# A change to a kernel

A Trainium2 kernel in Tile. Each change is traced through the code before it is run; then its result is given, and at the end why.

## The inputs

From the reference program:

~~~python
D_MODEL = 1024
BATCH = 1
SEQ = 1024
DEPTH = 1
N_MIXERS = 3
CONF_CONV_WIDTH = 31
POOL_WINDOWS = (2, 4, 8, 16)
POOL_GROUPS = len(POOL_WINDOWS)
POOL_GROUP_DIM = D_MODEL // POOL_GROUPS
SHORT_CONV_WIDTH = 3
FFN_CONV_WIDTH = 3
D_FF = 2816
RMS_EPS = 1e-6
LN_EPS = 1e-5
N_A = (DEPTH + N_MIXERS - 1) // N_MIXERS
N_B = (DEPTH + N_MIXERS - 2) // N_MIXERS
N_C = (DEPTH + N_MIXERS - 3) // N_MIXERS
GRID_W = 64
CTX_LEN = 256
D_HYENA = 512
HYENA_ORDER = 2
FILTER_EMB = 33
FILTER_WIDTH = 64
FILTER_TARGET = 1e-2
FAST_DECAY_PCT = 0.3
SLOW_DECAY_PCT = 1.5
N_HEADS = 4
HEAD_DIM = 64
D_ATTN = N_HEADS * 2 * HEAD_DIM
ROPE_BASE = 10000.0
Q_BLOCK = 128
D_FF_2 = ((8 * D_MODEL + 3 * 256 - 1) // (3 * 256)) * 256
EPS = 1e-6
OFF_Q = (HYENA_ORDER + 1) * D_HYENA
OFF_K = OFF_Q + D_ATTN
OFF_V = OFF_K + D_ATTN
OFF_G = OFF_V + D_ATTN
N_COLS = OFF_G + 2 * D_MODEL
_drawn_inputs = setup_inputs
def setup_inputs(seed=0):
    out = dict(first_inputs(seed))
    for name, value in second_inputs(seed + 1).items():
        if name != "x":
            out[name + "_2"] = value
    return out
def setup_inputs(seed=0):
    import zlib
    import numpy as np
    out = dict(_drawn_inputs(seed))
    spreads = {}
    factors = {'norm_pre_mix': 3.341,
     'norm_post_mix': 3.104,
     'norm_post_ffn': 3.889,
     'a_pw1_b': 7.538,
     'a_dw_b': 4.524,
     'a_ln_g': 2.956,
     'a_ln_b': 8.0,
     'a_pw2_b': 4.796,
     'f_dw_b': 6.905,
     'b_ada_2': 3.563,
     'g_mix_pre_2': 2.903,
     'g_mix_post_2': 4.299,
     'g_ffn_pre_2': 2.918,
     'g_ffn_post_2': 4.327,
     'hy_conv_b_2': 8.0,
     'hy_f_freq_2': 8.0,
     'lambda_q1_2': 4.681,
     'lambda_k1_2': 55.733,
     'att_subln_g_2': 36.738,
     'lambda_q2_2': 8.0,
     'lambda_k2_2': 8.0}
    for name, (base, spread) in spreads.items():
        noise = np.random.default_rng([zlib.crc32(name.encode()), seed]).standard_normal(out[name].shape)
        drawn = base * np.exp(spread * noise) if base else spread * noise
        out[name] = __import__('jax').numpy.asarray(drawn.astype(out[name].dtype))
    for name, factor in factors.items():
        out[name] = (out[name] * factor).astype(out[name].dtype)
    return out
~~~

## The kernel

This version passes the check below. Parts that the changes do not touch are left out, as marked.

~~~python
import math
from contextlib import ExitStack
import numpy as np
import concourse.bass as bass
import concourse.tile as tile
from concourse import mybir
from concourse.masks import make_identity
F32 = mybir.dt.float32
F32R = mybir.dt.float32r
AF = mybir.ActivationFunctionType
ALU = mybir.AluOpType
AX = mybir.AxisListType
P = 128
T = 1024
HT = 512
NM = 8
HALVES = (slice(0, HT), slice(HT, T))
VEC_PARTS = [
    ("npre", 8), ("npost", 8), ("npre_f", 8), ("npost_f", 8),
    ("pw1_b", 16), ("dw_w", 248), ("dw_b", 8), ("ln_g", 8), ("ln_b", 8), ("pw2_b", 8),
    ("fdw_w", 132), ("fdw_b", 44),
    ("gmixpre", 8), ("gmixpost", 8), ("gffnpre", 8), ("gffnpost", 8),
# ... lines 23 to 25 left out
VOFF = {}
NV = 0
# ... lines 28 to 30 left out
class Net:
    def __init__(self, tc, a, out, stop=None, dbg=None):
        self.tc, self.nc, self.a, self.out = tc, tc.nc, a, out
        self.stop, self.dbg = stop, dbg or {}
    def pool(self, ctx, name, bufs=1, space=None, side=None):
        kw = {} if space is None else {"space": space}
        if side:
            kw["side"] = side
        if space is not bass.MemoryType.DRAM:
            kw["reuse_waits"] = "tile"
        return ctx.enter_context(self.tc.tile_pool(name=name, bufs=bufs, **kw))
    def dump(self, name, tiles, w=T):
        if name in self.dbg:
            for m, t in enumerate(tiles):
                if t.dtype == F32R:
                    t = t.bitcast(F32)
                self.nc.sync.dma_start(self.dbg[name][m], t[:, t.shape[-1] - w :])
    def vec(self, name, j=0, n=1):
        o = VOFF[name] + j
        return self.vecs[:, o : o + n]
    def weight(self, src, name, where=None):
        nc, r = self.nc, self.ring
        raw = r.tile([P, T], F32, tag="wr", name=f"wr_{name}", bufs=self.ring_raw)
        nc.sync.dma_start(raw, src)
        if where is None:
            hi = r.tile([P, T], F32R, tag="wh", name=f"wh_{name}", bufs=self.ring_n)
            lo = r.tile([P, T], F32R, tag="wl", name=f"wl_{name}", bufs=self.ring_n)
        else:
            hi, lo = where(f"wh_{name}", F32R), where(f"wl_{name}", F32R)
        nc.scalar.copy(hi, raw)
        nc.gpsimd.tensor_tensor(out=lo, in0=raw, in1=hi.bitcast(F32), op=ALU.subtract)
        return hi, lo
    def mm3(self, ps, lh, ll, rh, rl, first, last):
        mm = self.nc.tensor.matmul
        mm(ps, lh, rh, start=first, stop=False)
        mm(ps, lh, rl, start=False, stop=False)
        mm(ps, ll, rh, start=False, stop=last)
    def gemm(self, ps, w, rhs, nk=8, koff=0):
        wh, wl = w
        for k in range(nk):
            c = slice((koff + k) * P, (koff + k + 1) * P)
            self.mm3(ps, wh[:, c], wl[:, c], rhs[0][k], rhs[1][k], k == 0, k == nk - 1)
    def sumsq(self, aps, name):
        nc = self.nc
        acc = self.small.tile([P, HT], F32, tag="ssq", name=f"ssq_{name}", bufs=2)
        for m, ap in enumerate(aps):
            if m == 0:
                nc.scalar.activation(acc, ap, AF.Square)
            else:
                sq = self.small.tile([P, HT], F32, tag="sq", name=f"sq_{name}_{m}", bufs=2)
                nc.scalar.activation(sq, ap, AF.Square)
                nc.vector.tensor_tensor(out=acc, in0=acc, in1=sq, op=ALU.add)
        return acc
    def rstd(self, acc, eps, name, inv_n=None, w=HT):
        nc, nb = self.nc, w // P
        ps = self.psm.tile([P, HT], F32, tag="st", name=f"st_{name}", bufs=2)
        ones = self.ones_d if inv_n is None else inv_n
        for j in range(nb):
            nc.tensor.matmul(ps[:, j : j + 1], acc[:, j * P : (j + 1) * P], ones[:, 0:1], start=True, stop=True)
        r = self.small.tile([P, nb], F32, tag="rst", name=f"rst_{name}", bufs=2)
        nc.vector.tensor_scalar(out=r, in0=ps[:, 0:nb], scalar1=eps, scalar2=None, op0=ALU.add)
        r2 = self.small.tile([P, nb], F32, tag="rst2", name=f"rst2_{name}", bufs=2)
        nc.gpsimd.tensor_tensor(out=r2, in0=r, in1=self.mhalf[:, 0:nb], op=ALU.pow)
        return self.bcast(r2, nb, name)
    def bcast(self, r, nb, name):
        nc = self.nc
        dg = self.small.tile([P, nb, P], F32, tag="diag", name=f"dg_{name}", bufs=1)
        nc.vector.tensor_tensor(
            out=dg, in0=self.ident.unsqueeze(1).broadcast_to([P, nb, P]),
            in1=r.unsqueeze(2).broadcast_to([P, nb, P]), op=ALU.mult,
        )
        pb = self.psm.tile([P, HT], F32, tag="st", name=f"stb_{name}", bufs=2)
        nc.tensor.matmul(pb[:, : nb * P], self.ones, dg.rearrange("p a b -> p (a b)"), start=True, stop=True)
        return pb
    def split(self, hi, lo, src, sh, lo_eng=None):
        nc = self.nc
        if sh is None:
            nc.scalar.copy(hi, src)
            (lo_eng or nc.vector).tensor_tensor(out=lo, in0=src, in1=hi.bitcast(F32), op=ALU.subtract)
        else:
            nc.scalar.activation(hi, src, AF.Identity, bias=sh, scale=1.0)
            nc.vector.scalar_tensor_tensor(out=lo, in0=src, scalar=sh, in1=hi.bitcast(F32), op0=ALU.add, op1=ALU.subtract)
    def pre_norm(self, x, A, sh, hs, H, name, w=HT):
        nc = self.nc
        r = self.rstd(self.sumsq([t[:, hs] for t in x], name), 1e-6, name)
        for m in range(NM):
            v = self.small.tile([P, HT], F32, tag="nv", name=f"nv_{name}_{m}", bufs=3)
            nc.vector.scalar_tensor_tensor(out=v, in0=x[m][:, hs], scalar=A[:, m : m + 1], in1=r, op0=ALU.mult, op1=ALU.mult)
            self.split(H[0][m][:, hs], H[1][m][:, hs], v, sh[:, m : m + 1])
    def post_norm(self, y, x, G, hs, name):
        nc = self.nc
        r = self.rstd(self.sumsq([t[:, hs] for t in y], name), 1e-6, name)
        for m in range(NM):
            v = self.small.tile([P, HT], F32, tag="nv", name=f"pv_{name}_{m}", bufs=3)
            nc.vector.scalar_tensor_tensor(out=v, in0=y[m][:, hs], scalar=G[:, m : m + 1], in1=r, op0=ALU.mult, op1=ALU.mult)
            nc.vector.tensor_tensor(out=x[m][:, hs], in0=x[m][:, hs], in1=v, op=ALU.add)
    def new_h(self, name):
        hh = [self.hp.tile([P, T], F32R, tag="hh", name=f"hh_{name}_{m}", bufs=NM) for m in range(NM)]
        hl = [self.hp.tile([P, T], F32R, tag="hl", name=f"hl_{name}_{m}", bufs=NM) for m in range(NM)]
        return hh, hl
    def half(self, H, hs):
        return [t[:, hs] for t in H[0]], [t[:, hs] for t in H[1]]
    def cond(self, name, new=None):
        nc = self.nc
        t = new(f"c_{name}") if new else self.gv.tile([P, T], F32, tag=f"c_{name}", name=f"c_{name}")
        nc.sync.dma_start(t, self.a[name].unsqueeze(0).broadcast_to([P, T]))
        nc.scalar.activation(t, t, AF.Silu)
        return t
    def gemv(self, wname, dst, c, js):
        for j in js:
            w = self.gv.tile([P, T], F32, tag="gw", name=f"gw_{wname}_{j}", bufs=2)
            self.nc.sync.dma_start(w, self.a[wname][j])
            self.dot(w, w, c, dst[:, j : j + 1])
    def vadd(self, dst, a, b):
        self.nc.vector.tensor_tensor(out=dst, in0=a, in1=b, op=ALU.add)
    def gain(self, dst, sc, g):
        self.nc.vector.scalar_tensor_tensor(out=dst, in0=sc, scalar=1.0, in1=g, op0=ALU.add, op1=ALU.mult)
    def run(self):
        with ExitStack() as ctx:
# ... lines 150 to 155 left out
            with ExitStack() as c:
# ... lines 157 to 162 left out
                with ExitStack() as c1:
                    H = self.mixer1(c1)
                if self.stop == "mixer1":
                    return
                with ExitStack() as c1:
                    H = self.ffn1(c1, H)
# ... lines 169 to 178 left out
            with ExitStack() as c:
# ... lines 180 to 185 left out
                with ExitStack() as c1:
                    H = self.mixer2(c1)
# ... lines 188 to 191 left out
    def setup(self, ctx):
        nc = self.nc
        cp = self.cp = self.pool(ctx, "const")
        self.vecs = cp.tile([P, NV], F32, tag="vecs", name="vecs")
        nc.sync.dma_start(self.vecs, self.a["vecs"])
        self.ident = cp.tile([P, P], F32, tag="ident", name="ident")
        make_identity(nc, self.ident)
        self.ones = cp.tile([P, P], F32, tag="ones", name="ones")
        nc.vector.memset(self.ones, 1.0)
        self.ones_d = cp.tile([P, P], F32, tag="onesd", name="ones_d")
        nc.vector.memset(self.ones_d, 1.0 / T)
        self.ones_h = cp.tile([P, 1], F32, tag="onesh", name="ones_h")
        nc.vector.memset(self.ones_h, 1.0 / P)
        self.mhalf = cp.tile([P, 8], F32, tag="mhalf", name="mhalf")
        nc.vector.memset(self.mhalf, -0.5)
        self.mod = cp.tile([P, 48], F32, tag="mod", name="mod")
        self.ada = cp.tile([P, 48], F32, tag="ada", name="ada")
        self.adac = cp.tile([P, 16], F32, tag="adac", name="adac")
        self.der = cp.tile([P, 9 * 8], F32, tag="der", name="der")
        dp = self.pool(ctx, "dram", space=bass.MemoryType.DRAM)
        d = lambda name, shape: dp.tile(shape, F32, tag=name, name=name)
# ... lines 213 to 227 left out
    def dv(self, i):
        return self.der[:, 8 * i : 8 * i + 8]
    def mixer1(self, ctx):
# ... lines 231 to 234 left out
        x = [pa.tile([P, T], F32, tag="A", name=f"x_{m}", bufs=NM) for m in range(NM)]
# ... lines 236 to 242 left out
        H = self.new_h("h1")
        for hi, hs in enumerate(HALVES):
            self.pre_norm(x, self.dv(0), mod[:, 0:8], hs, H, f"n1{hi}")
        self.dump("h1h", H[0])
        self.dump("h1l", H[1])
        u = [pb.tile([P, 32 + T], F32, tag="B", name=f"u_{m}", bufs=NM) for m in range(NM)]
        cv = [pa.tile([P, T], F32, tag="A", name=f"cv_{m}", bufs=NM) for m in range(NM)]
        for m in range(NM):
            nc.gpsimd.memset(u[m][:, 0:32], 0.0)
            wg = self.weight(a["pw1"][8 + m], f"pw1g{m}")
            wa = self.weight(a["pw1"][m], f"pw1a{m}")
            pg = self.psg.tile([P, T], F32, tag="mm", name=f"pg_{m}", bufs=2)
            pA = self.psg.tile([P, T], F32, tag="mm", name=f"pA_{m}", bufs=2)
            sg = pb.tile([P, T], F32, tag="sg", name=f"sg_{m}", bufs=2)
            for hs in HALVES:
                self.gemm(pg[:, hs], wg, self.half(H, hs))
                nc.scalar.activation(sg[:, hs], pg[:, hs], AF.Sigmoid, bias=self.vec("pw1_b", 8 + m), scale=1.0)
            for hs in HALVES:
                self.gemm(pA[:, hs], wa, self.half(H, hs))
# ... lines 262 to 270 left out
        H = self.new_h("h2")
        for hi, hs in enumerate(HALVES):
            self.layer_norm(cv, hs, H, f"ln{hi}")
        self.dump("h2h", H[0])
# ... lines 275 to 279 left out
        y = [pb.tile([P, 32 + T], F32, tag="B", name=f"y_{m}", bufs=NM)[:, 0:T] for m in range(NM)]
        x = [pa.tile([P, T], F32, tag="A", name=f"xr_{m}", bufs=NM) for m in range(NM)]
        for m in range(NM):
            nc.sync.dma_start(x[m], a["xT"][m])
        for hi, hs in enumerate(HALVES):
            for m in range(NM):
                w = self.weight(a["pw2"][m], f"pw2_{hi}_{m}")
                ps = self.psg.tile([P, HT], F32, tag="dn", name=f"py_{hi}_{m}", bufs=2)
                self.gemm(ps, w, self.half(H, hs))
                nc.scalar.activation(y[m][:, hs], ps, AF.Identity, bias=self.vec("pw2_b", m), scale=1.0)
        self.dump("y1", y)
        H = self.new_h("h3")
        for hi, hs in enumerate(HALVES):
            self.post_norm(y, x, self.dv(1), hs, f"r1{hi}")
            self.pre_norm(x, self.dv(2), mod[:, 24:32], hs, H, f"n2{hi}")
# ... lines 295 to 298 left out
        return H
    def conv31(self, acc, u, m, hs):
        nc = self.nc
        w = lambda k: self.vec("dw_w", m * 31 + k)
        src = lambda k: u[:, 2 + k + hs.start : 2 + k + hs.stop]
        nc.vector.tensor_scalar(out=acc[:, hs], in0=src(30), scalar1=w(30), scalar2=self.vec("dw_b", m), op0=ALU.mult, op1=ALU.add)
        for k in range(30):
            nc.vector.scalar_tensor_tensor(out=acc[:, hs], in0=src(k), scalar=w(k), in1=acc[:, hs], op0=ALU.mult, op1=ALU.add)
    def layer_norm(self, cv, hs, H, name):
        nc = self.nc
        pm = self.psm.tile([P, HT], F32, tag="st", name=f"mu_{name}", bufs=2)
        for m in range(NM):
            nc.tensor.matmul(pm, self.ones_d, cv[m][:, hs], start=m == 0, stop=m == NM - 1)
        for m in range(NM):
            nc.vector.tensor_tensor(out=cv[m][:, hs], in0=cv[m][:, hs], in1=pm, op=ALU.subtract)
        r = self.rstd(self.sumsq([t[:, hs] for t in cv], name), 1e-5, name)
        for m in range(NM):
            v = self.small.tile([P, HT], F32, tag="nv", name=f"lv_{name}_{m}", bufs=3)
            nc.vector.scalar_tensor_tensor(out=v, in0=cv[m][:, hs], scalar=self.vec("ln_g", m), in1=r, op0=ALU.mult, op1=ALU.mult)
            s = self.small.tile([P, HT], F32, tag="nv", name=f"ls_{name}_{m}", bufs=3)
            nc.scalar.activation(s, v, AF.Silu, bias=self.vec("ln_b", m), scale=1.0)
            self.split(H[0][m][:, hs], H[1][m][:, hs], s, None)
    def down(self, grp, G, Y, first, last, name):
        nc = self.nc
        wd = [self.weight(self.a[name][i], f"{name}{i}") for i in grp]
        order = [(hs, m) for hs in HALVES for m in range(NM)] if last else [(hs, m) for m in range(NM) for hs in HALVES]
        for hs, m in order:
            ps = self.psg.tile([P, HT], F32, tag="dn", name=f"pd_{name}_{grp[0]}_{m}_{hs.start}", bufs=2)
            c = slice(m * P, (m + 1) * P)
            for n, i in enumerate(grp):
                gh, gl = G[i]
                self.mm3(ps, wd[n][0][:, c], wd[n][1][:, c], gh[:, hs], gl[:, hs], n == 0, n == len(grp) - 1)
            if first:
                nc.scalar.copy(Y[m][:, hs], ps)
            else:
                nc.vector.tensor_tensor(out=Y[m][:, hs], in0=Y[m][:, hs], in1=ps, op=ALU.add)
    def ffn(self, up, dn, nf, Y, n=2, hook=None):
        groups = [list(range(i, min(i + n, nf))) for i in range(0, nf, n)]
        G = {}
        for gi, grp in enumerate(groups):
            for i in grp:
                if i not in G:
                    G[i] = up(i)
            if gi + 1 < len(groups):
                j = groups[gi + 1][0]
                G[j] = up(j)
            self.down(grp, G, Y, gi == 0, gi == len(groups) - 1, dn)
            for i in grp:
                del G[i]
            if hook:
                hook(gi)
    def ffn1(self, ctx, H):
# ... lines 351 to 353 left out
        NT = 14
        Y = [yp.tile([P, T], F32, tag="Y", name=f"y2_{m}", bufs=NM) for m in range(NM)]
        c2, cc = (self.cond(n, lambda m: tp.tile([P, T], F32, tag="T", name=m, bufs=NT)) for n in ("c2", "cctx"))
        def up(i):
            v = []
            for kind in range(2):
                ch = i + 22 * kind
                w = self.weight(a["up1"][ch], f"up1_{ch}")
                ps = self.psg.tile([P, T], F32, tag="mm", name=f"pu_{ch}", bufs=2)
                for hs in HALVES:
                    self.gemm(ps[:, hs], w, self.half(H, hs))
                t = tp.tile([P, T], F32, tag="T", name=f"fv_{ch}", bufs=NT)
                wv = lambda k: self.vec("fdw_w", 3 * ch + k)
                nc.scalar.activation(t, ps, AF.Identity, bias=self.vec("fdw_b", ch), scale=wv(2))
                for k in (1, 0):
                    s = 2 - k
                    nc.vector.scalar_tensor_tensor(
                        out=t[:, s:], in0=ps[:, : T - s], scalar=wv(k), in1=t[:, s:], op0=ALU.mult, op1=ALU.add)
                v.append(t)
            nc.scalar.activation(v[0], v[0], AF.Silu)
            nc.vector.tensor_tensor(out=v[1], in0=v[0], in1=v[1], op=ALU.mult)
            gh = tp.tile([P, T], F32R, tag="T", name=f"fgh_{i}", bufs=NT)
            gl = tp.tile([P, T], F32R, tag="T", name=f"fgl_{i}", bufs=NT)
            self.split(gh, gl, v[1], None)
            return gh, gl
        def hook(gi):
            js = range(6 * gi, min(6 * gi + 6, 48))
            for j in js:
                w = tp.tile([P, T], F32, tag="T", name=f"gwa_{j}", bufs=NT)
                nc.sync.dma_start(w, a["ada_w"][j])
                if j < 16:
                    jk = tp.tile([P, T], F32, tag="T", name=f"gja_{j}", bufs=NT)
                    self.dot(jk, w, cc, self.adac[:, j : j + 1])
                self.dot(w, w, c2, self.ada[:, j : j + 1])
# ... lines 388 to 396 left out
        x = [tp.tile([P, T], F32, tag="T", name=f"x2_{m}", bufs=NT) for m in range(NM)]
# ... lines 398 to 400 left out
        H = self.new_h("h4")
        for hi, hs in enumerate(HALVES):
            self.post_norm(Y, x, self.dv(3), hs, f"r2{hi}")
            self.pre_norm(x, self.dv(4), ada[:, 0:8], hs, H, f"n3{hi}")
        for m in range(NM):
# ... lines 406 to 411 left out
    def ffn2(self, ctx, H):
# ... lines 413 to 415 left out
        NT = 10
        Y = [yp.tile([P, T], F32, tag="Y", name=f"y4_{m}", bufs=NM) for m in range(NM)]
        def up(i):
            wg = self.weight(a["gate2"][i], f"g2_{i}")
            pg = self.psg.tile([P, T], F32, tag="mm", name=f"pg2_{i}", bufs=2)
            t = tp.tile([P, T], F32, tag="T", name=f"s2_{i}", bufs=NT)
            gh = tp.tile([P, T], F32R, tag="T", name=f"g2h_{i}", bufs=NT)
            gl = tp.tile([P, T], F32R, tag="T", name=f"g2l_{i}", bufs=NT)
# ... lines 424 to 427 left out
            pu = self.psg.tile([P, T], F32, tag="mm", name=f"pu2_{i}", bufs=2)
# ... lines 429 to 434 left out
        x = [tp.tile([P, T], F32, tag="T", name=f"x4_{m}", bufs=NT) for m in range(NM)]
        for m in range(NM):
            nc.sync.dma_start(x[m], self.d_x3[m])
        for hi, hs in enumerate(HALVES):
            self.post_norm(Y, x, self.dv(8), hs, f"r4{hi}")
            for m in range(NM):
                nc.sync.dma_start(self.out[m][:, hs], x[m][:, hs])
        self.dump("y4", Y)
    def dot(self, junk, w, c, dst):
        self.nc.vector.tensor_tensor_reduce(
            out=junk, in0=w, in1=c, op0=ALU.mult, op1=ALU.add, scale=1.0, scalar=0.0, accum_out=dst)
    def const_r(self, pool, src, shape, tag, name, bufs=1):
        t = pool.tile(shape, F32R, tag=tag, name=name, bufs=bufs)
        self.nc.gpsimd.dma_start(t, src)
        return t
    def sin(self, pool, ps, bias, freq, outs, name):
        nc = self.nc
        C = 12582912.0
        s = pool.tile([P, T], F32, tag="sn", name=f"sn_{name}")
        k = pool.tile([P, T], F32, tag="snk", name=f"snk_{name}")
# ... lines 455 to 462 left out
    def filters(self, ctx):
# ... lines 464 to 466 left out
        w1 = fp.tile([66, P], F32, tag="w1", name="hw1")
        nc.sync.dma_start(w1, a["hw1"])
        z = fp.tile([66, T], F32, tag="z", name="hz")
        nc.sync.dma_start(z, a["k_z"])
        w2 = fp.tile([P, P], F32, tag="w2", name="hw2")
        nc.sync.dma_start(w2, a["hw2"])
        h1 = fp.tile([P, T], F32, tag="h1", name="hh1")
        p1 = ps.tile([P, T], F32, tag="ml", name="p1")
# ... lines 475 to 477 left out
        p2 = ps.tile([P, T], F32, tag="ml", name="p2")
        for hs in HALVES:
            nc.tensor.matmul(p2[:, hs], w2, h1[:, hs], start=True, stop=True)
        hd = [fp.tile([65, T], F32, tag=f"hd{d}", name=f"hd{d}") for d in range(2)]
        for d in range(2):
            nc.gpsimd.memset(hd[d][64:65, :], 1.0)
        self.sin(fp, p2, self.vec("hb2"), self.vec("hfreq"), [(hd[0][0:64], slice(0, 64)), (hd[1][0:64], slice(64, P))], "2")
        w3 = fp.tile([65, 2048], F32, tag="w3", name="hw3")
        nc.sync.dma_start(w3, a["hw3"])
        delta = fp.tile([P, 512], F32, tag="delta", name="delta")
        nc.sync.dma_start(delta, a["k_delta"].unsqueeze(0).broadcast_to([P, 512]))
        tneg = fp.tile([P, 16], F32, tag="tneg", name="tneg")
        nc.sync.dma_start(tneg, a["k_tneg"])
        db = fp.tile([1, 1024], F32, tag="db", name="db")
        nc.sync.dma_start(db, a["hdb"].unsqueeze(0))
        f1 = self.const_r(fp, a["k_f1"], [P, 8, P], "f1", "f1")
        for n in range(2):
            for g in range(8):
                parts = []
                for d in range(2):
                    pf = ps.tile([P, 512], F32, tag="pf", name=f"pf_{n}_{g}_{d}", bufs=2)
                    lh = hd[d].rearrange("p (r g) -> p g r", g=8)[:, g]
                    nc.tensor.matmul(pf, lh, w3[:, n * 1024 + d * 512 : n * 1024 + d * 512 + 512], start=True, stop=True)
                    dec = fp.tile([P, 512], F32, tag="dec", name=f"dec_{n}_{g}_{d}", bufs=2)
                    nc.scalar.activation(dec, delta, AF.Exp, scale=tneg[:, d * 8 + g : d * 8 + g + 1])
                    f = fp.tile([P, 512], F32, tag="f", name=f"f_{n}_{g}_{d}", bufs=2)
                    nc.vector.tensor_tensor(out=f, in0=pf, in1=dec, op=ALU.mult)
                    if g == 0 and d == 0:
                        nc.vector.tensor_tensor(out=f[0:1], in0=f[0:1], in1=db[:, n * 512 : n * 512 + 512], op=ALU.add)
                    hi = fp.tile([P, 512], F32R, tag="fhi", name=f"fhi_{n}_{g}_{d}", bufs=4)
                    lo = fp.tile([P, 512], F32R, tag="flo", name=f"flo_{n}_{g}_{d}", bufs=4)
                    self.split(hi, lo, f, None, nc.gpsimd)
                    parts.append((hi, lo))
                for ri in range(2):
                    pr = ps.tile([P, 512], F32, tag="pr", name=f"pr_{n}_{g}_{ri}", bufs=2)
                    for d in range(2):
                        self.mm3(pr, f1[:, 4 * d + 2 * ri], f1[:, 4 * d + 2 * ri + 1], parts[d][0], parts[d][1], d == 0, d == 1)
                    ev = fp.tile([P, 512], F32, tag="fev", name=f"fev_{n}_{g}_{ri}", bufs=3)
                    nc.scalar.copy(ev, pr)
                    nc.sync.dma_start(self.d_fs[n][ri, 8 * g : 8 * g + 8].rearrange("b j c -> (b j) c"), ev)
        for n in range(2):
            for j in range(16):
                hi, lo = self.spec_in(fp, self.d_fs[n], j, f"f{n}_{j}", nc.gpsimd)
                f2 = self.const_r(fp, a["k_fg"][j][:, 0:2], [P, 2, P], "f2", f"f2_{n}_{j}", 3)
                pr = ps.tile([P, 512], F32, tag="pr", name=f"pq_{n}_{j}", bufs=2)
                self.mm3(pr, f2[:, 0], f2[:, 1], hi, lo, True, True)
                ev = fp.tile([P, 512], F32, tag="fev", name=f"fe2_{n}_{j}", bufs=3)
                nc.scalar.copy(ev, pr)
                nc.sync.dma_start(self.d_f[n][:, j], ev)
    def spec_in(self, pool, src, j, name, eng=None):
        nc = self.nc
        raw = pool.tile([P, 512], F32, tag="xr", name=f"xr_{name}", bufs=3)
        nc.sync.dma_start(raw, src.rearrange("r b j c -> (r b) j c")[:, j])
        return self.split_new(pool, raw, "x", name, eng)
    def split_new(self, pool, raw, tag, name, eng=None, bufs=2):
        w = raw.shape[-1]
        hi = pool.tile([P, w], F32R, tag=f"{tag}h", name=f"{tag}h_{name}", bufs=bufs)
        lo = pool.tile([P, w], F32R, tag=f"{tag}l", name=f"{tag}l_{name}", bufs=bufs)
        self.split(hi, lo, raw, None, eng)
        return hi, lo
    def hyena(self, hp):
# ... lines 539 to 541 left out
        tile_ = lambda tag, name, bufs, dt=F32: hp.tile([P, 512], dt, tag=tag, name=name, bufs=bufs)
        bank = lambda name: self.psm.tile([P, 512], F32, tag="st", name=name, bufs=2)
# ... lines 544 to 547 left out
        def forward(n, g, z):
            for ri in range(2):
                pr = bank(f"ps1_{n}_{g}_{ri}")
                self.mm3(pr, f1[:, 2 * ri], f1[:, 2 * ri + 1], z[0], z[1], True, True)
                ev = tile_("ev", f"ev_{n}_{g}_{ri}", 2)
                nc.scalar.copy(ev, pr)
                nc.sync.dma_start(rows(self.d_s[n], ri, g), ev)
        def spec_a(n, j):
            r = raw(f"xr_{n}_{j}", flat(self.d_s[n])[:, j])
            k = self.const_r(hp, a["k_fg"][j], [P, 6, P], "fg", f"fg_{n}_{j}", 2)
            fa = self.load(tile_("fa", f"fa_{n}_{j}", 2), self.d_f[n][:, j])
            fb = tile_("fb", f"fb_{n}_{j}", 2)
            nc.sync.dma_start(fb[0:64], self.d_f[n][64:128, j])
            nc.sync.dma_start(fb[64:128], self.d_f[n][0:64, j])
            return split(r, f"x{n}_{j}"), k, fa, fb
        def spec_b(n, j, st):
            (hi, lo), k, fa, fb = st
            pr = bank(f"ps2_{n}_{j}")
            self.mm3(pr, k[:, 0], k[:, 1], hi, lo, True, True)
            prods = []
            for q, ft in enumerate((fa, fb)):
                nc.vector.tensor_tensor(out=ft, in0=pr, in1=ft, op=ALU.mult)
                prods.append(self.split_new(hp, ft, f"p{q}", f"{n}_{j}", nc.gpsimd if q else None, bufs=1))
            return prods, k
        def spec_c(n, j, st):
            prods, k = st
            pw = bank(f"pw_{n}_{j}")
            for q in range(2):
                self.mm3(pw, k[:, 2 + 2 * q], k[:, 3 + 2 * q], prods[q][0], prods[q][1], q == 0, q == 1)
            ev = tile_("ev", f"evw_{n}_{j}", 2)
            nc.scalar.copy(ev, pw)
            nc.sync.dma_start(flat(self.d_w[n])[:, j], ev)
        def inv_a(n, g):
            w = [split(raw(f"wr_{n}_{g}_{ri}", rows(self.d_w[n], ri, g)), f"w{n}_{g}_{ri}", nc.gpsimd if ri else None) for ri in range(2)]
            return w, raw(f"xt_{n}_{g}", self.d_xt[n][g])
        def inv_b(n, g, st):
            w, t = st
            py = bank(f"py_{n}_{g}")
            for ri in range(2):
                self.mm3(py, g1[:, 2 * ri], g1[:, 2 * ri + 1], w[ri][0], w[ri][1], ri == 0, ri == 1)
            nc.vector.tensor_tensor(out=t, in0=py, in1=t, op=ALU.mult)
            return split(t, f"z{n + 1}_{g}") if n == 0 else t
        def inv_c(n, g, t):
            if n == 0:
                forward(1, g, t)
                return
            pt = bank(f"pt_{g}")
            for c in range(4):
                nc.tensor.transpose(pt[:, c * P : (c + 1) * P], t[:, c * P : (c + 1) * P], self.ident)
            ev = tile_("ev", f"evz_{g}", 2)
            nc.scalar.copy(ev, pt)
            nc.sync.dma_start(
                self.d_z2[:, :, g * P : (g + 1) * P].rearrange("m p r -> p m r"), ev.rearrange("p (m r) -> p m r", m=4))
        def pipe(n, count, first, second, third):
            q1 = q2 = None
            for i in range(count + 2):
                if i >= 2:
                    third(n, i - 2, q2)
                if 1 <= i <= count:
                    q2 = second(n, i - 1, q1)
                if i < count:
                    q1 = first(n, i)
                yield
        start = lambda n, g: split(raw(f"zin_{g}", self.d_zt[g]), f"z0_{g}")
        yield from pipe(0, 8, start, lambda n, g, z: z, forward)
        for n in range(2):
            yield from pipe(n, 16, spec_a, spec_b, spec_c)
            yield from pipe(n, 8, inv_a, inv_b, inv_c)
    def load(self, t, src):
        self.nc.sync.dma_start(t, src)
        return t
    def context(self, tp, NT):
        nc, a = self.nc, self.a
        C = 256
        tiles = lambda name, dt: [tp.tile([P, 4, C], dt, tag="T", name=f"{name}_{i}", bufs=NT) for i in range(2)]
# ... lines 623 to 625 left out
        at = lambda t, m: t[m // 4][:, m % 4]
        acc = self.small.tile([P, HT], F32, tag="ssq", name="ssq_c", bufs=2)
        for m in range(NM):
            if m == 0:
                nc.scalar.activation(acc[:, :C], at(cx, m), AF.Square)
            else:
                sq = self.small.tile([P, HT], F32, tag="sq", name=f"sq_c_{m}", bufs=2)
                nc.scalar.activation(sq[:, :C], at(cx, m), AF.Square)
                nc.vector.tensor_tensor(out=acc[:, :C], in0=acc[:, :C], in1=sq[:, :C], op=ALU.add)
        r = self.rstd(acc, 1e-6, "ctx", w=C)
        ch, cl = tiles("chh", F32R), tiles("chl", F32R)
        for m in range(NM):
            v = self.small.tile([P, HT], F32, tag="nv", name=f"nv_c_{m}", bufs=3)
# ... lines 639 to 641 left out
        for h in range(4):
            w = self.weight(a["win"][16 + h], f"wkc{h}")
            pc = self.psg.tile([P, HT], F32, tag="dn", name=f"pkc_{h}", bufs=2)
            self.gemm(pc[:, :C], w, cH)
            t = self.small.tile([P, HT], F32, tag="nv", name=f"tkc_{h}", bufs=3)
            nc.scalar.copy(t[:, :C], pc[:, :C])
            nc.sync.dma_start(self.d_k[h][:, T : T + C], t[:, :C])
        ps = [self.psg.tile([P, HT], F32, tag="dn", name=f"pvc_{t}", bufs=2) for t in range(2)]
        for i in range(4):
            wh, wl = self.weight(a["wv"][i], f"wvc{i}")
            for t in range(2):
                ts = slice(t * P, (t + 1) * P)
                for q in range(2):
                    k = 2 * i + q
                    c = slice(q * 512, q * 512 + 512)
                    self.mm3(ps[t], cH[0][k][:, ts], cH[1][k][:, ts], wh[:, c], wl[:, c], k == 0, k == NM - 1)
        for t in range(2):
            v = self.small.tile([P, HT], F32, tag="nv", name=f"tvc_{t}", bufs=3)
            nc.scalar.copy(v, ps[t])
            nc.sync.dma_start(self.d_v[8 + t], v)
    def project(self, ctx, H):
# ... lines 663 to 666 left out
        NT = 6
        new = lambda name, dt=F32: tp.tile([P, T], dt, tag="T", name=name, bufs=NT)
        conv = self.hyena(hp)
        def columns(ch, name, each=None):
            w = self.weight(a["win"][ch], f"w{name}")
            ps = self.psg.tile([P, T], F32, tag="mm", name=f"p{name}", bufs=2)
            for hs in HALVES:
                self.gemm(ps[:, hs], w, self.half(H, hs))
                if each:
                    each(ps, hs)
                if ch >= 5:
                    next(conv, None)
            return ps
        for ch in range(12):
            ps = columns(ch, f"hy{ch}")
            t = new(f"hu_{ch}")
            wv = lambda k: self.vec("hyc_w", 3 * ch + k)
            nc.scalar.activation(t, ps, AF.Identity, bias=self.vec("hyc_b", ch), scale=wv(1))
            nc.vector.scalar_tensor_tensor(out=t[:, 1:], in0=ps[:, : T - 1], scalar=wv(0), in1=t[:, 1:], op0=ALU.mult, op1=ALU.add)
            nc.vector.scalar_tensor_tensor(out=t[:, : T - 1], in0=ps[:, 1:], scalar=wv(2), in1=t[:, : T - 1], op0=ALU.mult, op1=ALU.add)
# ... lines 687 to 689 left out
            for g4 in range(2):
                pt = self.psg.tile([P, HT], F32, tag="dn", name=f"pht_{ch}_{g4}", bufs=2)
# ... lines 692 to 695 left out
            nc.sync.dma_start(dst[:, :, cb * P : (cb + 1) * P].rearrange("g p c -> p g c"), o.rearrange("p (g c) -> p g c", g=8))
        wv = [self.weight(a["wv"][i], f"wv{i}", new if i == 3 else None) for i in range(4)]
        for t in range(8):
            ps = self.psg.tile([P, HT], F32, tag="dn", name=f"pv_{t}", bufs=2)
            ts = slice(t * P, (t + 1) * P)
            for k in range(NM):
                c = slice((k % 2) * 512, (k % 2) * 512 + 512)
                self.mm3(ps, H[0][k][:, ts], H[1][k][:, ts], wv[k // 2][0][:, c], wv[k // 2][1][:, c], k == 0, k == NM - 1)
            v = new(f"v_{t}")
            nc.scalar.copy(v[:, :HT], ps)
            nc.sync.dma_start(self.d_v[t], v[:, :HT])
            next(conv, None)
        cos = self.load(xp.tile([P, T], F32, tag="cos", name="cos"), a["k_cos"])
        sin = self.load(xp.tile([P, T], F32, tag="sin", name="sin"), a["k_sin"])
        for kind, base, dst in (("q", 12, self.d_q), ("k", 16, self.d_k)):
            for h in range(4):
# ... lines 712 to 715 left out
                nc.vector.tensor_tensor(out=t, in0=t, in1=cos, op=ALU.mult)
                nc.gpsimd.tensor_tensor(out=s, in0=s, in1=sin, op=ALU.mult)
                nc.vector.tensor_tensor(out=t, in0=t, in1=s, op=ALU.add)
                nc.sync.dma_start(dst[h][:, 0:T], t)
# ... lines 720 to 723 left out
        for _ in conv:
            pass
    def attention(self, ctx):
        nc, a = self.nc, self.a
        NK = 1280
        KC = 10
        SC = 0.125
        qp = self.pool(ctx, "attq")
        ep = self.pool(ctx, "atte")
        sp = self.small = self.pool(ctx, "atts")
        pss = self.pool(ctx, "attps", space=bass.MemoryType.PSUM)
        psm = self.psm = self.pool(ctx, "attpt", space=bass.MemoryType.PSUM)
        V = [[], []]
        for t in range(KC):
            raw = sp.tile([P, HT], F32, tag="vr", name=f"vr_{t}", bufs=3)
            nc.sync.dma_start(raw, self.d_v[t])
            hi, lo = (qp.tile([P, HT], F32R, tag=f"v{q}", name=f"v{q}_{t}", bufs=KC) for q in "hl")
            self.split(hi, lo, raw, None, nc.gpsimd)
            V[0].append(hi), V[1].append(lo)
        lams = sp.tile([P, 4, 64], F32, tag="lams", name="lams")
        for i, n in enumerate(("lq1", "lk1", "lq2", "lk2")):
            nc.sync.dma_start(lams[:, i], a[n].unsqueeze(0).broadcast_to([P, 64]))
        lv = sp.tile([P, 4], F32, tag="lv", name="lv")
# ... lines 747 to 749 left out
        nlam = sp.tile([P, 1], F32, tag="nlam", name="nlam")
# ... lines 751 to 753 left out
        sub = sp.tile([P, 1], F32, tag="sub", name="sub")
        nc.vector.tensor_scalar(out=sub, in0=self.vec("subln"), scalar1=1.0 - lam_init, scalar2=None, op0=ALU.mult)
        def heads(h):
            Q, Kh, Kl = [], [], []
            for i in range(2):
                rows = slice(64 * i, 64 * i + 64)
                qr = qp.tile([P, T], F32, tag="qr", name=f"qr_{h}_{i}", bufs=1)
                kr = qp.tile([P, NK], F32, tag="kr", name=f"kr_{h}_{i}", bufs=1)
                for b in range(2):
                    nc.sync.dma_start(qr[64 * b : 64 * b + 64], self.d_q[h][rows])
                    nc.sync.dma_start(kr[64 * b : 64 * b + 64], self.d_k[h][rows])
                q = qp.tile([P, T], F32R, tag="q", name=f"q_{h}_{i}", bufs=3)
                nc.scalar.copy(q, qr)
                nc.vector.tensor_tensor(out=q[64:128], in0=qr[64:128], in1=q[64:128].bitcast(F32), op=ALU.subtract)
                kh = qp.tile([P, NK], F32R, tag="kh", name=f"kh_{h}_{i}", bufs=3)
                nc.scalar.copy(kh, kr)
                kl = qp.tile([P, NK], F32R, tag="kl", name=f"kl_{h}_{i}", bufs=3)
                nc.gpsimd.tensor_tensor(out=kl, in0=kr, in1=kh.bitcast(F32), op=ALU.subtract)
                Q.append(q), Kh.append(kh), Kl.append(kl)
            return Q, Kh, Kl
        def scores(u, qkk, r0):
            Q, Kh, Kl = qkk
            qs = slice(u % 8 * P, u % 8 * P + P)
            e, s = [], sp.tile([P, 8], F32, tag="s", name=f"s_{u}", bufs=4)
            for i in range(2):
                S = pss.tile([P, NK], F32, tag="S", name=f"S_{u}_{i}", bufs=2)
                for n0 in range(0, NK, 512):
                    ns = slice(n0, min(n0 + 512, NK))
                    nc.tensor.matmul(S[:, ns], Q[i][:, qs], Kh[i][:, ns], start=True, stop=False)
                    nc.tensor.matmul(S[:, ns], Q[i][:, qs], Kl[i][:, ns], start=False, stop=True)
                mx, nb = s[:, 3 * i : 3 * i + 1], s[:, 3 * i + 1 : 3 * i + 2]
                nc.vector.reduce_max(out=mx, in_=S, axis=AX.X)
                nc.vector.tensor_scalar(out=nb, in0=mx, scalar1=-SC, scalar2=None, op0=ALU.mult)
                t = ep.tile([P, NK], F32, tag="e", name=f"e_{u}_{i}", bufs=5)
                nc.scalar.activation(t, S, AF.Exp, bias=nb, scale=SC, accum_out=s[:, 3 * i + 2 : 3 * i + 3])
                e.append(t)
            nc.vector.reciprocal(s[:, 6:7], s[:, 5:6])
            nc.vector.reciprocal(r0[:, u % 4 : u % 4 + 1], s[:, 2:3])
            nc.vector.scalar_tensor_tensor(out=s[:, 7:8], in0=s[:, 6:7], scalar=s[:, 2:3], in1=nlam, op0=ALU.mult, op1=ALU.mult)
            if u % 2:
                nc.gpsimd.tensor_scalar(out=e[1], in0=e[1], scalar1=s[:, 7:8], scalar2=None, op0=ALU.mult)
                nc.gpsimd.tensor_tensor(out=e[0], in0=e[0], in1=e[1], op=ALU.add)
            else:
                nc.vector.scalar_tensor_tensor(out=e[0], in0=e[1], scalar=s[:, 7:8], in1=e[0], op0=ALU.mult, op1=ALU.add)
            return e[0]
        def turn(u, e, ah, al):
            o = u % 4 * P
            for k0 in range(0, KC, 4):
                n = min(4, KC - k0)
                pt = psm.tile([P, HT], F32, tag="st", name=f"pt_{u}_{k0}", bufs=2)
                for k in range(n):
                    nc.tensor.transpose(pt[:, k * P : (k + 1) * P], e[:, (k0 + k) * P : (k0 + k + 1) * P], self.ident)
                src = pt[:, : n * P].rearrange("p (k q) -> p k q", k=n)
                dh, dl = (x[:, k0 : k0 + n, o : o + P] for x in (ah, al))
                nc.scalar.copy(dh, src)
                nc.vector.tensor_tensor(out=dl, in0=src, in1=dh.bitcast(F32), op=ALU.subtract)
        def values(h, qh, ah, al, r0):
            po = psm.tile([P, HT], F32, tag="st", name=f"po_{h}_{qh}", bufs=2)
            vc = slice(h * P, h * P + P)
            for k in range(KC):
                self.mm3(po, V[0][k][:, vc], V[1][k][:, vc], ah[:, k], al[:, k], k == 0, k == KC - 1)
            o = sp.tile([P, HT], F32, tag="o", name=f"o_{h}_{qh}", bufs=2)
            nc.scalar.copy(o, po)
            rb = self.bcast(r0, 4, f"r0_{h}_{qh}")
            nc.vector.tensor_tensor(out=o, in0=o, in1=rb, op=ALU.mult)
            sq = sp.tile([P, HT], F32, tag="sq", name=f"osq_{h}_{qh}", bufs=1)
            nc.scalar.activation(sq, o, AF.Square)
            r = self.rstd(sq, 1e-6, f"on_{h}_{qh}", inv_n=self.ones_h)
            nc.vector.scalar_tensor_tensor(out=o, in0=o, scalar=sub, in1=r, op0=ALU.mult, op1=ALU.mult)
            nc.sync.dma_start(self.d_on[h][:, qh * HT : (qh + 1) * HT], o)
        U, LAG = 32, 1
        work, grp, qkk = {}, {}, {}
        for u in range(U + LAG + 1):
            if u < U:
                h = u // 8
                if u % 8 == 0:
                    qkk[h] = heads(h)
                if u % 4 == 0:
                    ah, al = (ep.tile([P, KC, HT], F32R, tag=f"a{q}", name=f"a{q}_{u}", bufs=1) for q in "hl")
                    grp[u // 4] = ah, al, sp.tile([P, 4], F32, tag="r0", name=f"r0_{u}", bufs=2)
                work[u] = scores(u, qkk[h], grp[u // 4][2])
            w = u - LAG
            if 0 <= w < U:
                turn(w, work.pop(w), *grp[w // 4][:2])
            if 0 <= w < U and w % 4 == 3:
                values(w // 8, w // 4 % 2, *grp.pop(w // 4))
    def mixer2(self, ctx):
        nc, a = self.nc, self.a
        zp = self.pool(ctx, "mxz")
        tp = self.pool(ctx, "mxt")
        NT = 6
        zz = []
        for nm, src in (("z", self.d_z2), ("o", self.d_on)):
            hs_, ls_ = [], []
            for c in range(4):
                raw = tp.tile([P, T], F32, tag="T", name=f"{nm}r_{c}", bufs=NT)
                nc.sync.dma_start(raw, src[c])
                hi = zp.tile([P, T], F32R, tag="zh", name=f"{nm}h_{c}", bufs=8)
                lo = zp.tile([P, T], F32R, tag="zl", name=f"{nm}l_{c}", bufs=8)
                view = raw.rearrange("p (g r) -> p r g", g=8) if nm == "z" else raw
                shape = (lambda t: t.rearrange("p (r g) -> p r g", g=8)) if nm == "z" else (lambda t: t)
                self.split(shape(hi), shape(lo), view, None)
                hs_.append(hi), ls_.append(lo)
            zz.append((hs_, ls_))
        M = self.new_h("mx")
        for mm in range(4):
            ws = [self.weight(a[n][mm], f"{n}{mm}") for n in ("hyup", "attup")]
            for q in range(2):
                m = 2 * mm + q
                g = []
                for b in range(2):
                    t = tp.tile([P, T], F32, tag="T", name=f"g_{m}_{b}", bufs=NT)
                    nc.sync.dma_start(t, self.d_gate[8 * b + m])
                    g.append(t)
                for b in range(2):
                    ps = self.psg.tile([P, T], F32, tag="mm", name=f"pm_{m}_{b}", bufs=2)
                    for hs in HALVES:
                        self.gemm(ps[:, hs], ws[b], self.half(zz[b], hs), 4, 4 * q)
                        nc.vector.tensor_tensor(out=g[b][:, hs], in0=g[b][:, hs], in1=ps[:, hs], op=ALU.mult)
                for hs in HALVES:
                    nc.gpsimd.tensor_tensor(out=g[0][:, hs], in0=g[0][:, hs], in1=g[1][:, hs], op=ALU.add)
                    self.split(M[0][m][:, hs], M[1][m][:, hs], g[0][:, hs], None)
        self.dump("mxh", M[0])
        y = [zp.tile([P, T], F32, tag="zh", name=f"y3_{m}", bufs=8) for m in range(NM)]
        x = [zp.tile([P, T], F32, tag="zl", name=f"x3_{m}", bufs=8) for m in range(NM)]
        for m in range(NM):
            nc.sync.dma_start(x[m], self.d_x2[m])
        for hi, hs in enumerate(HALVES):
            for m in range(NM):
                w = self.weight(a["wout"][m], f"wout_{hi}_{m}")
                ps = self.psg.tile([P, HT], F32, tag="dn", name=f"py3_{hi}_{m}", bufs=2)
                self.gemm(ps, w, self.half(M, hs))
                nc.scalar.copy(y[m][:, hs], ps)
        self.dump("y3", y)
        H = self.new_h("h5")
        for hi, hs in enumerate(HALVES):
            self.post_norm(y, x, self.dv(6), hs, f"r3{hi}")
            self.pre_norm(x, self.dv(7), self.ada[:, 24:32], hs, H, f"n4{hi}")
        for m in range(NM):
            nc.sync.dma_start(self.d_x3[m], x[m])
        self.dump("x3", x)
        self.dump("h5h", H[0])
        self.dump("h5l", H[1])
        return H
def _cols(v):
    return np.ascontiguousarray(np.asarray(v).reshape(-1, P).T)
def _wchunks(w):
    k, m = w.shape
    return np.ascontiguousarray(w.reshape(k // P, P, m // P, P).transpose(2, 1, 0, 3)).reshape(m // P, P, k)
def _taps(w):
    k, c = w.shape
    return np.ascontiguousarray(w.reshape(k, c // P, P).transpose(2, 1, 0)).reshape(P, -1)
# ... lines 906 to 951 left out
def _parts(m):
    def rnd(v):
        f, e = np.frexp(v)
        return np.ldexp(np.round(f * 4096.0), e - 12)
    hi = rnd(m)
    return hi.astype(np.float32), rnd(m - hi).astype(np.float32)
def constants():
    pi = math.pi
    o = {}
    L = T
# ... lines 962 to 973 left out
    A, J = np.arange(16)[:, None], np.arange(16)[None]
# ... lines 975 to 980 left out
    for d in range(2):
        for m in (re, im):
            s = np.where(np.arange(16) % 2 == 1, -1.0, 1.0) if d else np.ones(16)
            blocks += list(_parts(exp1(m * s[None])))
    o["k_f1"] = np.ascontiguousarray(np.stack(blocks, axis=1))
# ... lines 986 to 992 left out
    for j in range(16):
        f, ga, gb = np.zeros((P, P)), np.zeros((P, P)), np.zeros((P, P))
        if j:
# ... lines 996 to 999 left out
            gb[:, :64], gb[:, 64:] = np.concatenate([-s.T] * 2), np.concatenate([c.T] * 2)
        else:
            t0, t16 = 2 * pi * ((B * 32 * R) % 2048) / 2048, 2 * pi * ((B * (16 + 32 * R)) % 2048) / 2048
            f[:64, :32], f[:64, 64:96] = np.cos(t0), -np.sin(t0)
# ... lines 1004 to 1016 left out
    pos = np.stack([np.arange(L) // 64, np.arange(L) % 64]).astype(np.float64)
    ang = pos[:, None, None, :] * inv[None, None, :, None] * np.ones((1, 2, 1, 1))
    sgn = np.array([-1.0, 1.0])[None, :, None, None]
    o["k_cos"] = np.tile(np.cos(ang).reshape(64, L), (2, 1)).astype(np.float32)
    o["k_sin"] = np.tile((sgn * np.sin(ang)).reshape(64, L), (2, 1)).astype(np.float32)
    return o
def kernel(**inputs):
    import concourse.bacc as _bacc
    from concourse.bass_utils import run_bass_kernel_spmd as _run
    nc = _bacc.Bacc("TRN2", target_bir_lowering=False, num_devices=1)
    ins = layouts(inputs)
    aps = {k: nc.dram_tensor(f"in_{k}", v.shape, mybir.dt.from_np(v.dtype), kind="ExternalInput").ap() for k, v in ins.items()}
    out = nc.dram_tensor("out_0", (NM, P, T), F32, kind="ExternalOutput").ap()
    with tile.TileContext(nc) as tc:
        Net(tc, aps, out).run()
    r = _run(nc, [{f"in_{k}": v for k, v in ins.items()}], core_ids=[0])
    got = np.asarray(r.results[0]["out_0"]).reshape(T, T)
    return np.ascontiguousarray(got.T)[None]
~~~

## The check

Each version is built for the chip and then run in the instruction-level simulator with its race detector on. The run must end, and the outputs must be finite and agree with the reference within bounds. A version can fail by a data race, a semaphore race, a deadlock, NaN or inf, wrong values, a read of memory that it has not written, or a refusal by the build. The simulator fills memory that was never written with NaN and refuses most reads of bytes that still belong to an earlier tile. Tile gives a tile its slot at its first write; tiles of one tag take their slots in the order in which the code first writes them, while other ready work may be reordered; a deadlock over slots is found when the kernel is built.

## Change 1, to the kernel above

~~~diff
--- before.py
+++ after.py
@@ -81,17 +81,18 @@
                 nc.scalar.activation(sq, ap, AF.Square)
                 nc.vector.tensor_tensor(out=acc, in0=acc, in1=sq, op=ALU.add)
         return acc
-    def rstd(self, acc, eps, name, inv_n=None, w=HT):
+    def rstd(self, acc, eps, name, w=HT):
+        return self.bcast(self.rstd_tok(acc, eps, name, self.ones_d, w), w // P, name)
+    def rstd_tok(self, acc, eps, name, ones, w=HT):
         nc, nb = self.nc, w // P
         ps = self.psm.tile([P, HT], F32, tag="st", name=f"st_{name}", bufs=2)
-        ones = self.ones_d if inv_n is None else inv_n
         for j in range(nb):
             nc.tensor.matmul(ps[:, j : j + 1], acc[:, j * P : (j + 1) * P], ones[:, 0:1], start=True, stop=True)
         r = self.small.tile([P, nb], F32, tag="rst", name=f"rst_{name}", bufs=2)
         nc.vector.tensor_scalar(out=r, in0=ps[:, 0:nb], scalar1=eps, scalar2=None, op0=ALU.add)
         r2 = self.small.tile([P, nb], F32, tag="rst2", name=f"rst2_{name}", bufs=2)
         nc.gpsimd.tensor_tensor(out=r2, in0=r, in1=self.mhalf[:, 0:nb], op=ALU.pow)
-        return self.bcast(r2, nb, name)
+        return r2
     def bcast(self, r, nb, name):
         nc = self.nc
         dg = self.small.tile([P, nb, P], F32, tag="diag", name=f"dg_{name}", bufs=1)
@@ -791,7 +792,7 @@
             nc.vector.reciprocal(r0[:, u % 4 : u % 4 + 1], s[:, 2:3])
             nc.vector.scalar_tensor_tensor(out=s[:, 7:8], in0=s[:, 6:7], scalar=s[:, 2:3], in1=nlam, op0=ALU.mult, op1=ALU.mult)
             if u % 2:
-                nc.gpsimd.tensor_scalar(out=e[1], in0=e[1], scalar1=s[:, 7:8], scalar2=None, op0=ALU.mult)
+                nc.scalar.activation(e[1], e[1], AF.Copy, scale=s[:, 7:8])
                 nc.gpsimd.tensor_tensor(out=e[0], in0=e[0], in1=e[1], op=ALU.add)
             else:
                 nc.vector.scalar_tensor_tensor(out=e[0], in0=e[1], scalar=s[:, 7:8], in1=e[0], op0=ALU.mult, op1=ALU.add)
@@ -804,39 +805,47 @@
                 for k in range(n):
                     nc.tensor.transpose(pt[:, k * P : (k + 1) * P], e[:, (k0 + k) * P : (k0 + k + 1) * P], self.ident)
                 src = pt[:, : n * P].rearrange("p (k q) -> p k q", k=n)
-                dh, dl = (x[:, k0 : k0 + n, o : o + P] for x in (ah, al))
+                dh, dl = (x[k0 // 4][:, :, o : o + P] for x in (ah, al))
                 nc.scalar.copy(dh, src)
                 nc.vector.tensor_tensor(out=dl, in0=src, in1=dh.bitcast(F32), op=ALU.subtract)
         def values(h, qh, ah, al, r0):
             po = psm.tile([P, HT], F32, tag="st", name=f"po_{h}_{qh}", bufs=2)
             vc = slice(h * P, h * P + P)
             for k in range(KC):
-                self.mm3(po, V[0][k][:, vc], V[1][k][:, vc], ah[:, k], al[:, k], k == 0, k == KC - 1)
+                self.mm3(po, V[0][k][:, vc], V[1][k][:, vc], ah[k // 4][:, k % 4], al[k // 4][:, k % 4], k == 0, k == KC - 1)
             o = sp.tile([P, HT], F32, tag="o", name=f"o_{h}_{qh}", bufs=2)
             nc.scalar.copy(o, po)
+            yield
             rb = self.bcast(r0, 4, f"r0_{h}_{qh}")
             nc.vector.tensor_tensor(out=o, in0=o, in1=rb, op=ALU.mult)
             sq = sp.tile([P, HT], F32, tag="sq", name=f"osq_{h}_{qh}", bufs=1)
             nc.scalar.activation(sq, o, AF.Square)
-            r = self.rstd(sq, 1e-6, f"on_{h}_{qh}", inv_n=self.ones_h)
+            yield
+            r2 = self.rstd_tok(sq, 1e-6, f"on_{h}_{qh}", self.ones_h)
+            yield
+            r = self.bcast(r2, 4, f"on_{h}_{qh}")
             nc.vector.scalar_tensor_tensor(out=o, in0=o, scalar=sub, in1=r, op0=ALU.mult, op1=ALU.mult)
             nc.sync.dma_start(self.d_on[h][:, qh * HT : (qh + 1) * HT], o)
-        U, LAG = 32, 1
-        work, grp, qkk = {}, {}, {}
-        for u in range(U + LAG + 1):
+        U = 32
+        work, grp, qkk, late = {}, {}, {}, []
+        for u in range(U + 6):
             if u < U:
                 h = u // 8
                 if u % 8 == 0:
                     qkk[h] = heads(h)
                 if u % 4 == 0:
-                    ah, al = (ep.tile([P, KC, HT], F32R, tag=f"a{q}", name=f"a{q}_{u}", bufs=1) for q in "hl")
-                    grp[u // 4] = ah, al, sp.tile([P, 4], F32, tag="r0", name=f"r0_{u}", bufs=2)
+                    ah, al = (
+                        [ep.tile([P, n, HT], F32R, tag=f"a{q}{i}", name=f"a{q}{i}_{u}", bufs=1 if i else 2) for i, n in enumerate((4, 4, 2))]
+                        for q in "hl")
+                    grp[u // 4] = ah, al, sp.tile([P, 4], F32, tag="r0", name=f"r0_{u}", bufs=3)
                 work[u] = scores(u, qkk[h], grp[u // 4][2])
-            w = u - LAG
+            w = u - 1
+            for g in late:
+                next(g, None)
             if 0 <= w < U:
                 turn(w, work.pop(w), *grp[w // 4][:2])
             if 0 <= w < U and w % 4 == 3:
-                values(w // 8, w // 4 % 2, *grp.pop(w // 4))
+                late.append(values(w // 8, w // 4 % 2, *grp.pop(w // 4)))
     def mixer2(self, ctx):
         nc, a = self.nc, self.a
         zp = self.pool(ctx, "mxz")
~~~

### Trace

1. The hunks in order.
   - `rstd` loses `inv_n` and becomes `rstd_tok` followed by `bcast`. `rstd_tok` uses tags `st`, `rst`, `rst2` and returns `r2` `[P, nb]`.
   - On odd units in `scores`, the scaling of `e[1]` moves from `nc.gpsimd.tensor_scalar` to `nc.scalar.activation(..., AF.Copy, scale=s[:, 7:8])`.
   - `turn` writes `x[k0 // 4][:, :, o : o + P]`, one of three tiles, in place of a slice of one `[P, 10, 512]` tile.
   - `values` reads `ah[k // 4][:, k % 4]` and becomes a generator with three yields.
   - The loop runs `U + 6` trips. Tags `ah0..ah2` and `al0..al2` take 2, 1, 1 slots, `r0` takes 3, and `late` holds the generators.

2. Do all callers fit the new `rstd`? `pre_norm`, `post_norm` and `layer_norm` pass `acc`, an eps and a name. `context` passes `w=C` = 256, so `rstd_tok` computes nb = 2 and `bcast` gets `w // P` = 2. The only printed use of `inv_n` was in `values`, which now calls `rstd_tok(sq, 1e-6, ..., self.ones_h)`. `ones_h` is `[P, 1]`, and `ones[:, 0:1]` is inside it. It was filled with 1/128 in `setup`. The sequence of matmul, add, pow, diagonal and broadcast is the old one, so norms elsewhere are unaltered. Parts of `project` and `run` are left out; no printed line there passes `inv_n`.

3. Is the activation legal, and are its operands written? Input and output are both the F32 SBUF tile `e[1]`, element for element in place. The Trainium skill's page on ScalarE activation tables says scale may be an immediate or a per-partition SBUF pointer; its other page on activation lists copy among the functions carried in every table set. `s[:, 7:8]` is `[P, 1]` F32, written two lines above by `nc.vector.scalar_tensor_tensor`, whose inputs are `s[:, 6:7]`, `s[:, 2:3]` and `nlam`. The result is `e[1] * s7`, what GpSimd produced. The neighbour `nc.gpsimd.tensor_tensor(out=e[0], in0=e[0], in1=e[1], op=ALU.add)` now reads ScalarE's output. Both are accesses of a Tile tile, so the RAW edge is tracked and a semaphore is generated.

4. Shapes in `turn`. KC = 10 gives k0 = 0, 4, 8 and n = 4, 4, 2. The index `k0 // 4` is 0, 1, 2 and the tiles hold 4, 4, 2 rows of 512. `dh` is `[P, 4, 128]`, `[P, 4, 128]`, `[P, 2, 128]`, and `src` is `p (k q)` with the same k. o = u % 4 * 128 covers 0, 128, 256, 384, so four units fill all 512 columns.
   - In `values`, k = 0..3 reads tile 0, k = 4..7 tile 1, and k = 8, 9 tile 2 rows 0 and 1. Every column read has a writer, and `V[.][k]` still pairs with key block k.

5. Does the delayed `values` read its group before the next group takes its slot? Running the loop:
   - u = 4: group 1's tiles are named but not written; `scores(4)` writes the new `r0`; `late` is empty; `turn(3)` finishes group 0; the generator for group 0 is appended.
   - u = 5: `scores(5)`, then `next(g, None)` traces all 30 matmuls of group 0 and `nc.scalar.copy(o, po)`. Only then does `turn(4)` first write `ah0_4`, `ah1_4` and `ah2_4`.
   - So for tags with one slot, every accessor of group 0's tile is traced before group 1's first write. Tag 0 has two slots and waits less.
   - u = 9 repeats this for group 1: `turn(7)` ran at u = 8, and segment one comes before `turn(8)`. The one-slot tags close by `for g in late:` standing above `turn`.

6. What survives across the yields?
   - `r0` of group 0 is fully written at u = 3 and read at u = 6 by `bcast(r0, 4, ...)`. Group 1 first writes its own at u = 4 and group 2 at u = 8, and there are 3 slots.
   - `o` is written at u = 5 and last read by the store at u = 8; the next `o` comes at u = 9, with 2 slots.
   - `sq` (one slot) is written at u = 6 and read at u = 7; the next is at u = 10. `r2` crosses from u = 7 to u = 8; `rst2` has 2 slots.
   - `diag` has one slot and is consumed by the matmul in each `bcast`.

7. Can the two `st` banks lock up? Order at u = 5: `po`, then three `pt`; at u = 6: `stb_r0`, three `pt`; at u = 7: `st_on`, three `pt`; at u = 8: `stb_on`, three `pt`. Each segment ends after the last read of its bank: `po` by the copy to `o`, `rb` by the multiply, `ps` by the add, `r` by the final `scalar_tensor_tensor`. None is held over a yield. A bank therefore waits only for instructions traced earlier, which, with the one-slot tags closed as in step 5, gives no cycle. `po` also keeps its own bank, so a transpose cannot clear the accumulation bits of its open group.

8. Does the last group finish? w = 31 falls at u = 32, where the generator is appended. Its four steps come at u = 33, 34, 35, 36, and the range ends at u = 37. The fourth step contains the store to `self.d_on[3][:, 512:1024]`; the call at 37 returns the default. Group 0's steps are at 5, 6, 7, 8, one per trip, and exhausted generators do nothing. All eight halves of `d_on` are written before `mixer2` reads them.

9. Space per partition. `a` tiles grow from 2 x 20480 = 40960 to 2 x (2 x 8192 + 8192 + 4096) = 57344 bytes.
   - attq: v 40960, qr 4096, kr 5120, q 12288, kh 15360, kl 15360, together 93184.
   - atte: e 25600 + 57344 = 82944.
   - atts: vr 6144, lams 1024, o 4096, sq 2048, diag 2048, small ones below 1 KiB, about 16000.
   - const: about 5 to 6 KiB; the full vector list is partly left out.
   - The sum is near 198000 against about 208 KiB (212992), some 15 KB spare.
   - Could the weight ring also be open? The opening lines in `run` are left out. PSUM points against the earlier block being open: S takes 2 x 3 banks and `st` 2, all 8, so the `psg` and `psm` pools of that block must be closed here. A ring in an outer scope cannot be formed from the printed lines, and remains the one open quantity.

10. Weighing. The riskiest new access is the late read of the one-slot tiles `ah1`, `ah2`, `al1`, `al2` in the first generator step, and it is closed by the `next(g, None)` loop preceding `turn`. The scalar-engine multiply is arithmetic-equal and tracked. No fault is established; residual doubt lies in the added 16 KiB beside unseen pools, and slightly in the builder's handling of Copy with a pointer scale. The forecast is that the version passes.

Verdict before the run: it passes the check (chance of passing: 88 in 100).

### Result

The version passed the check.

## Why change 1 passed

A near version deadlocked:

~~~text
DeadlockException: Deadlock detected!
Tile ah1_4_13949 (needed by I-14041, InstTensorCopy from kernel.py::809) is waiting for a slot of tag 'ah1' of pool 'atte' (bufs=1); all of that tag's slots are held by ah1_0_13775.
Tile po_0_0_14048 (needed by I-14049, InstMatmult from kernel.py::65) is waiting for a slot of tag 'st' of pool 'attpt' (bufs=2); all of that tag's slots are held by pt_4_4_14036, pt_4_8_14043.
Tile ah2_4_13950 (needed by I-14046, InstTensorCopy from kernel.py::809) is waiting for a slot of tag 'ah2' of pool 'atte' (bufs=1); all of that tag's slots are held by ah2_0_13776.
[cut]
~~~

From that version to this one:

~~~diff
--- before.py
+++ after.py
@@ -841,8 +841,8 @@
                 work[u] = scores(u, qkk[h], grp[u // 4][2])
             w = u - 1
+            for g in late:
+                next(g, None)
             if 0 <= w < U:
                 turn(w, work.pop(w), *grp[w // 4][:2])
-            for g in late:
-                next(g, None)
             if 0 <= w < U and w % 4 == 3:
                 late.append(values(w // 8, w // 4 % 2, *grp.pop(w // 4)))
~~~

The place that could most easily break is the late read of `ah1`, `ah2`, `al1` and `al2`, which have one slot each. The first part of the `values` generator reads group 0's tiles at u = 5, the same trip in which `turn(4)` first writes group 1's. In this version `for g in late: next(g, None)` precedes `turn(...)`. So po_0_0 and the 30 matmuls are traced before any pt_4 tile, and the old tiles' last readers never stand behind the new writers.

The near version differs only in that order, and its message shows the cycle. I-14041 needs ah1_4, whose slot is held by ah1_0. ah1_0 is freed only by the matmuls into po_0_0, and I-14049 waits for an `st` bank. Both banks are held by pt_4_4 and pt_4_8, whose copies into ah1_4 and ah2_4 (I-14041, I-14046) are themselves waiting. The pt_4_0 chunk is not in the shown waits; `ah0` has two slots.

The deciding rule is the check's statement that a tile gets its slot at its first write, in code order within a tag; the message confirms it. The kernel before the change called `values` directly after `turn` for w % 4 == 3, before `turn(4)`, so its one-slot tiles were safe.

On a chip. No chip run of this version is shown, and a pass in the simulator leaves that open.

The trace in hindsight. The forecast was right, and step 5 decided it: "segment one comes before `turn(8)`" and its u = 5 counterpart are the order that the near version reversed. Step 7 gave the other half of the cycle, the order of the `st` banks at u = 5, "`po`, then three `pt`"; its remark that no bank is held over a yield holds for the near version too and does not separate the two. Recounted: 57344 bytes for the a tiles against 40960, 93184 for attq, 82944 for atte, eight PSUM banks, last generator steps at u = 33 to 36. Step 9 rested on left-out lines of `run` for pools open outside `attention`, inferring from the PSUM count; the pass settles that the space fits. It also settles that the builder accepts `AF.Copy` with a pointer scale.

To carry over. When a consumer of single-slot tiles is deferred to a later loop trip, check that its reads are traced before the next group's first write, and that its own PSUM bank is not queued behind banks whose evacuation needs those same slots.
